# Reordering the front end: adaLN weight loads, modulation products, activation transposes and the first two projection tiles

A Trainium2 kernel in raw Bass, reviewed for correctness before it was run.

## The reference

~~~python
import functools
import jax, jax.numpy as jnp
from jax import lax
import numpy as np
D_MODEL = 1024
BATCH = 1
SEQ = 512
DEPTH = 1
DEC_BATCH = 8
DEC_SEQ = 1
PAST_LEN = 256
PAGE_SIZE = 128
HEAD_DIM = 64
N_HEADS_A = 8
N_HEADS_B = 8
N_IDX_HEADS = 8
IDX_DIM = 64
TOPK_MAX = 256
D_FF = 4 * D_MODEL
Q_BLOCK = 128
FORGET_BIAS = 2.0
EPS = 1e-6
MASK_VALUE = -1e30
WIDTH_A = N_HEADS_A * HEAD_DIM
WIDTH_B = N_HEADS_B * HEAD_DIM
IN_SIZES = (WIDTH_A, WIDTH_A, WIDTH_A, WIDTH_B, WIDTH_B, WIDTH_B, N_IDX_HEADS * IDX_DIM, IDX_DIM, N_IDX_HEADS, N_HEADS_B, D_MODEL, D_MODEL)
D_IN = 3 * WIDTH_A + 3 * WIDTH_B + N_IDX_HEADS * IDX_DIM + IDX_DIM + N_IDX_HEADS + N_HEADS_B + 2 * D_MODEL
kernel_name = 'hybrid_dsa_fox_decode_step'
def rms_norm(x, g):
    xf = x.astype(jnp.float32)
    y = xf * lax.rsqrt(jnp.mean(xf * xf, axis=-1, keepdims=True) + EPS)
    return (y * g.astype(jnp.float32)).astype(x.dtype)
def topk_count(n_keys):
    return max(1, min(TOPK_MAX, n_keys // 4))
def alibi_slopes():
    return jnp.exp2(-8.0 * jnp.arange(1, N_HEADS_A + 1, dtype=jnp.float32) / N_HEADS_A)
def take_rows(a, idx):
    return jax.vmap(lambda ab, ib: ab[ib])(a, idx)
def project(h, w_in, b_forget, g_qa, g_ka, g_qb, g_kb):
    B, T, _ = h.shape
    z = h @ w_in
    cuts = [int(i) for i in np.cumsum(IN_SIZES)[:-1]]
    qa, ka, va, qb, kb, vb, qi, ki, wi, fl, ga, gb = jnp.split(z, cuts, axis=-1)
    heads = lambda a, n: a.reshape(B, T, n, HEAD_DIM)
    qa = rms_norm(heads(qa, N_HEADS_A), g_qa)
    ka = rms_norm(heads(ka, N_HEADS_A), g_ka)
    va = heads(va, N_HEADS_A)
    qb = rms_norm(heads(qb, N_HEADS_B), g_qb)
    kb = rms_norm(heads(kb, N_HEADS_B), g_kb)
    vb = heads(vb, N_HEADS_B)
    qi = qi.reshape(B, T, N_IDX_HEADS, IDX_DIM)
    wi = wi * (N_IDX_HEADS ** -0.5)
    logf = jax.nn.log_sigmoid((fl + b_forget).astype(jnp.float32)).astype(h.dtype)
    return qa, ka, va, qb, kb, vb, qi, ki, wi, logf, ga, gb
def index_scores(qi, wi, ki, qpos, kpos):
    s = jnp.einsum('bthd,bsd->bths', qi, ki).astype(jnp.float32) * (IDX_DIM ** -0.5)
    s = jnp.einsum('bths,bth->bts', jax.nn.relu(s), wi.astype(jnp.float32))
    return jnp.where(kpos[None, None, :] <= qpos[None, :, None], s, MASK_VALUE)
def sparse_attend(q, k_sel, v_sel, qpos, sel):
    logits = jnp.einsum('bthd,btkhd->bhtk', q, k_sel).astype(jnp.float32) * (HEAD_DIM ** -0.5)
    dist = (qpos[None, :, None] - sel).astype(jnp.float32)
    logits = logits - alibi_slopes()[None, :, None, None] * dist[:, None]
    logits = jnp.where((dist >= 0)[:, None], logits, MASK_VALUE)
    p = jax.nn.softmax(logits, axis=-1).astype(v_sel.dtype)
    return jnp.einsum('bhtk,btkhd->bthd', p, v_sel)
def forget_attend(q, k, v, Fq, Fk, qpos, kpos):
    logits = jnp.einsum('bthd,bshd->bhts', q, k).astype(jnp.float32) * (HEAD_DIM ** -0.5)
    logits = logits + (jnp.transpose(Fq, (0, 2, 1))[:, :, :, None] - jnp.transpose(Fk, (0, 2, 1))[:, :, None, :])
    logits = jnp.where((kpos[None, :] <= qpos[:, None])[None, None], logits, MASK_VALUE)
    p = jax.nn.softmax(logits, axis=-1).astype(v.dtype)
    return jnp.einsum('bhts,bshd->bthd', p, v)
def prompt_mix(qa, ka, va, qb, kb, vb, qi, ki, wi, logf):
    B, S = qa.shape[:2]
    n_blk = S // Q_BLOCK
    k_top = topk_count(S)
    pos = jnp.arange(S)
    F = jnp.cumsum(logf.astype(jnp.float32), axis=1)
    def blocks(a):
        return jnp.moveaxis(a.reshape(B, n_blk, Q_BLOCK, *a.shape[2:]), 1, 0)
    def one_block(args):
        qa_b, qi_b, wi_b, qb_b, F_b, qpos = args
        scores = index_scores(qi_b, wi_b, ki, qpos, pos)
        _, sel = lax.top_k(scores, k_top)
        oa_b = sparse_attend(qa_b, take_rows(ka, sel), take_rows(va, sel), qpos, sel)
        ob_b = forget_attend(qb_b, kb, vb, F_b, F, qpos, pos)
        return oa_b, ob_b
    oa, ob = lax.map(one_block, (blocks(qa), blocks(qi), blocks(wi), blocks(qb), blocks(F), pos.reshape(n_blk, Q_BLOCK)))
    unblock = lambda a: jnp.moveaxis(a, 0, 1).reshape(B, S, *a.shape[3:])
    return unblock(oa), unblock(ob)
def sample_mix(layer, cache_k_a, cache_v_a, cache_k_idx, cache_k_b, cache_v_b, cache_logf_b, page_table,
               qa, ka, va, qb, kb, vb, qi, ki, wi, logf):
    DB, T = qa.shape[:2]
    page = cache_k_a.shape[2]
    past = page_table.shape[1] * page
    L = past + T
    qpos = past + jnp.arange(T)
    kpos = jnp.arange(L)
    def paged_rows(pool):
        return pool[layer, page_table].reshape(DB, past, *pool.shape[3:])
    def gather_selected(pool, new, sel):
        in_past = sel < past
        ps = jnp.minimum(sel, past - 1)
        phys = jax.vmap(lambda pt, i: pt[i])(page_table, ps // page)
        rows_past = pool[layer, phys, ps % page]
        rows_new = take_rows(new, jnp.clip(sel - past, 0, T - 1))
        return jnp.where(in_past[..., None, None], rows_past, rows_new)
    ki_all = jnp.concatenate([paged_rows(cache_k_idx), ki], axis=1)
    scores = index_scores(qi, wi, ki_all, qpos, kpos)
    _, sel = lax.top_k(scores, topk_count(L))
    oa = sparse_attend(qa, gather_selected(cache_k_a, ka, sel), gather_selected(cache_v_a, va, sel), qpos, sel)
    kb_all = jnp.concatenate([paged_rows(cache_k_b), kb], axis=1)
    vb_all = jnp.concatenate([paged_rows(cache_v_b), vb], axis=1)
    F = jnp.cumsum(jnp.concatenate([paged_rows(cache_logf_b), logf], axis=1).astype(jnp.float32), axis=1)
    ob = forget_attend(qb, kb_all, vb_all, F[:, past:], F, qpos, kpos)
    return oa, ob
def run_layer(x, c, mix, w_ada, b_ada, g_norm1, w_in, b_forget, g_qa, g_ka, g_qb, g_kb,
              w_o_a, w_o_b, w_out, g_norm2, w_up, w_down):
    B, T, _ = x.shape
    mod = (jax.nn.silu(c) @ w_ada + b_ada)[:, None, :]
    shift1, scale1, gate1, shift2, scale2, gate2 = jnp.split(mod, 6, axis=-1)
    h = rms_norm(x, g_norm1) * (1.0 + scale1) + shift1
    qa, ka, va, qb, kb, vb, qi, ki, wi, logf, ga, gb = project(h, w_in, b_forget, g_qa, g_ka, g_qb, g_kb)
    oa, ob = mix(qa, ka, va, qb, kb, vb, qi, ki, wi, logf)
    merged = (jax.nn.sigmoid(ga) * (oa.reshape(B, T, WIDTH_A) @ w_o_a)
              + jax.nn.sigmoid(gb) * (ob.reshape(B, T, WIDTH_B) @ w_o_b))
    x = x + gate1 * (merged @ w_out)
    h2 = rms_norm(x, g_norm2) * (1.0 + scale2) + shift2
    x = x + gate2 * (jnp.square(jax.nn.relu(h2 @ w_up)) @ w_down)
    return x, (ka, va, ki, kb, vb, logf)
def setup_inputs(seed: int = 0) -> dict:
    key = jax.random.key(seed)
    ks = jax.random.split(key, 32)
    n_pages = PAST_LEN // PAGE_SIZE
    n_pool = (5 * DEC_BATCH * n_pages) // 4
    f32 = jnp.float32
    nrm = lambda k, shape, s=1.0: (s * jax.random.normal(k, shape)).astype(f32)
    gain = lambda k, shape: (1.0 + 0.05 * jax.random.normal(k, shape)).astype(f32)
    x_prompt = nrm(ks[0], (BATCH, SEQ, D_MODEL))
    x_sample = nrm(ks[1], (DEC_BATCH, DEC_SEQ, D_MODEL))
    cache_k_a = nrm(ks[2], (DEPTH, n_pool, PAGE_SIZE, N_HEADS_A, HEAD_DIM))
    cache_v_a = nrm(ks[3], (DEPTH, n_pool, PAGE_SIZE, N_HEADS_A, HEAD_DIM))
    cache_k_idx = nrm(ks[4], (DEPTH, n_pool, PAGE_SIZE, IDX_DIM))
    cache_k_b = nrm(ks[5], (DEPTH, n_pool, PAGE_SIZE, N_HEADS_B, HEAD_DIM))
    cache_v_b = nrm(ks[6], (DEPTH, n_pool, PAGE_SIZE, N_HEADS_B, HEAD_DIM))
    cache_logf_b = jax.nn.log_sigmoid(FORGET_BIAS + jax.random.normal(ks[7], (DEPTH, n_pool, PAGE_SIZE, N_HEADS_B))).astype(f32)
    page_table = jax.random.permutation(ks[8], n_pool)[:DEC_BATCH * n_pages].reshape(DEC_BATCH, n_pages).astype(jnp.int32)
    c_prompt = nrm(ks[9], (BATCH, D_MODEL))
    c_sample = nrm(ks[10], (DEC_BATCH, D_MODEL))
    w_ada = nrm(ks[11], (DEPTH, D_MODEL, 6 * D_MODEL), 0.5 * D_MODEL ** -0.5)
    b_ada = nrm(ks[12], (DEPTH, 6 * D_MODEL), 0.02)
    g_norm1 = gain(ks[13], (DEPTH, D_MODEL))
    w_in = nrm(ks[14], (DEPTH, D_MODEL, D_IN), D_MODEL ** -0.5)
    b_forget = (FORGET_BIAS + 0.1 * jax.random.normal(ks[15], (DEPTH, N_HEADS_B))).astype(f32)
    g_qa = gain(ks[16], (DEPTH, HEAD_DIM))
    g_ka = gain(ks[17], (DEPTH, HEAD_DIM))
    g_qb = gain(ks[18], (DEPTH, HEAD_DIM))
    g_kb = gain(ks[19], (DEPTH, HEAD_DIM))
    w_o_a = nrm(ks[20], (DEPTH, WIDTH_A, D_MODEL), WIDTH_A ** -0.5)
    w_o_b = nrm(ks[21], (DEPTH, WIDTH_B, D_MODEL), WIDTH_B ** -0.5)
    w_out = nrm(ks[22], (DEPTH, D_MODEL, D_MODEL), D_MODEL ** -0.5)
    g_norm2 = gain(ks[23], (DEPTH, D_MODEL))
    w_up = nrm(ks[24], (DEPTH, D_MODEL, D_FF), D_MODEL ** -0.5)
    w_down = nrm(ks[25], (DEPTH, D_FF, D_MODEL), D_FF ** -0.5)
    return {'x_prompt': x_prompt, 'x_sample': x_sample,
            'cache_k_a': cache_k_a, 'cache_v_a': cache_v_a, 'cache_k_idx': cache_k_idx,
            'cache_k_b': cache_k_b, 'cache_v_b': cache_v_b, 'cache_logf_b': cache_logf_b,
            'page_table': page_table, 'c_prompt': c_prompt, 'c_sample': c_sample,
            'w_ada': w_ada, 'b_ada': b_ada, 'g_norm1': g_norm1, 'w_in': w_in, 'b_forget': b_forget,
            'g_qa': g_qa, 'g_ka': g_ka, 'g_qb': g_qb, 'g_kb': g_kb,
            'w_o_a': w_o_a, 'w_o_b': w_o_b, 'w_out': w_out,
            'g_norm2': g_norm2, 'w_up': w_up, 'w_down': w_down}
def reference(x_prompt, x_sample, cache_k_a, cache_v_a, cache_k_idx, cache_k_b, cache_v_b, cache_logf_b,
              page_table, c_prompt, c_sample, w_ada, b_ada, g_norm1, w_in, b_forget, g_qa, g_ka, g_qb, g_kb,
              w_o_a, w_o_b, w_out, g_norm2, w_up, w_down):
    y_p, y_s = x_prompt, x_sample
    states_p, states_s = [], []
    for l in range(DEPTH):
        lw = (w_ada[l], b_ada[l], g_norm1[l], w_in[l], b_forget[l], g_qa[l], g_ka[l], g_qb[l], g_kb[l],
              w_o_a[l], w_o_b[l], w_out[l], g_norm2[l], w_up[l], w_down[l])
        y_p, st_p = run_layer(y_p, c_prompt, prompt_mix, *lw)
        mix_s = functools.partial(sample_mix, l, cache_k_a, cache_v_a, cache_k_idx, cache_k_b, cache_v_b,
                                  cache_logf_b, page_table)
        y_s, st_s = run_layer(y_s, c_sample, mix_s, *lw)
        states_p.append(st_p)
        states_s.append(st_s)
    k_a_p, v_a_p, k_idx_p, k_b_p, v_b_p, logf_p = (jnp.stack(s) for s in zip(*states_p))
    k_a_s, v_a_s, k_idx_s, k_b_s, v_b_s, logf_s = (jnp.stack(s) for s in zip(*states_s))
    return (y_p, y_s, k_a_p, v_a_p, k_idx_p, k_b_p, v_b_p, logf_p, k_a_s, v_a_s, k_idx_s, k_b_s, v_b_s, logf_s)
_drawn_inputs = setup_inputs
def setup_inputs(seed=0):
    import zlib
    import numpy as np
    out = dict(_drawn_inputs(seed))
    spreads = {}
    factors = {'cache_logf_b': 3.36, 'g_qa': 8.0, 'g_qb': 27.516, 'g_norm2': 2.673}
    for name, (base, spread) in spreads.items():
        noise = np.random.default_rng([zlib.crc32(name.encode()), seed]).standard_normal(out[name].shape)
        drawn = base * np.exp(spread * noise) if base else spread * noise
        out[name] = __import__('jax').numpy.asarray(drawn.astype(out[name].dtype))
    for name, factor in factors.items():
        out[name] = (out[name] * factor).astype(out[name].dtype)
    return out
~~~

## The kernel before

This version passed the check below.

Parts that the change does not touch are left out, as marked.

~~~python
from contextlib import ExitStack
import numpy as np
import concourse.bass as bass
from concourse import mybir
ALU = mybir.AluOpType
ACT = mybir.ActivationFunctionType
F32 = mybir.dt.float32
F32R = mybir.dt.float32r
I32 = mybir.dt.int32
AX_X = mybir.AxisListType.X
P = 128
DM = 1024
SEQ = 512
NS = 8
T = SEQ + NS
HALF = T - SEQ // 2
CUT = [0, SEQ // 2, T]
H = 8
HD = 64
NCH = DM // P
QB = SEQ // P
PAGE = 128
NPAGE = 2
PAST = PAGE * NPAGE
L = PAST + 1
TOPK_P = 128
TOPK_S = L // 4
EPS = 1e-6
MASK = -1e30
TAKEN = -3e38
QK_SCALE = HD ** -0.5
SLOPES = [2.0 ** (-8.0 * (h + 1) / H) for h in range(H)]
QA, KA, VA, QBC, KBC, VBC, QI, KI, WI, FL, GA, GB = np.cumsum(
    [0, 512, 512, 512, 512, 512, 512, 512, 64, 8, 8, 1024]).tolist()
N_PAIRS = 8
T_SMALL, T_QI = 0, 1
T_PAIR = T_QI + 4
SLOTS = 8
HALVES_AT = [0, 1, 2, 3, 5, 7]
FIRST_HALF_AT = [4, 6]
T_GATE = T_PAIR + 3 * N_PAIRS
T_WO = T_GATE + 2 * NCH
T_MLP = T_WO + 2 * NCH
RAW = 4
SPL = 2
ADA_BLOCKS = 4
ADA_ORDER = [0, 2, 1, 3] + list(range(4, 12))
ADA_AT = [(p, s) for p in range(6) for s in range(0 if p in (1, 4) else 2, 4)]
N_H = NCH + 2
KEPT = list(range(T_WO + NCH + SPL, T_MLP)) + [T_MLP + 2, T_MLP + 3]
N_KEPT = NCH - SPL
W_OUT_DONE = 2 * (T_WO + NCH)
ROW_FL = 96
SHIFT2, SCALE2 = 24, 32
SIDE = [(1, 6), (1, 7), (2, 6), (2, 7),
# ... lines 56 to 58 left out
N_UNITS_S = 2 * NS
POOL_KEYS = [0, 1, 2, 3, 4, 5, 6, 7]
DVE_KEYS = [8, 9, 10, 11, 12, 13, 14, 15]
POOL_KEYS_AT = [(6, 5), (6, 7), (7, 0), (7, 2), (7, 3), (7, 5), (7, 6), (8, 0)]
DVE_KEYS_AT = [(8, 7), (9, 0), (9, 1), (9, 2), (9, 3)]
SUMS_AT = [(6, 7), (7, 0), (7, 1), (7, 3), (7, 4), (7, 6), (7, 7), (8, 1), (9, 0), (9, 0), (9, 1), (9, 2), (9, 3)]
PAGES_AT = [(6, 2), (6, 2), (6, 2), (7, 0), (7, 1), (7, 2), (7, 4), (7, 5), (7, 7), (8, 0), (8, 2), (8, 7), (8, 7), (9, 1), (9, 3)]
QUERY_AT = [(6, 3), (6, 3), (6, 6), (7, 0), (7, 1), (7, 3), (7, 4), (7, 6), (8, 4), (8, 4), (8, 7), (8, 7), (9, 1), (9, 1), (9, 3)]
INDEX_PAGES_AT = [(0, n // 2) for n in range(16)]
BATCHES_AT = [10, 11, 13, 14]
# ... lines 69 to 96 left out
def layer(nc, a):
    ctx = ExitStack()
    with ctx:
        def sem(name):
            return ctx.enter_context(nc.semaphore(name))
# ... lines 102 to 203 left out
        vbuf = [sb(f"vbuf{j}", [P, NPAGE, SEQ], F32, v_at)[0]
                for j, v_at in enumerate((dist_at, dist_at + 4096, at, at + 4096, at + 8192, kv0_at, place["at"], place["at"] + 4096))]
        assert place["at"] + 8192 <= nc.sbuf_usable_end
        assert dist_at + 8192 <= abias_at and at + 12288 <= padb_at + 8192
        kept_hi, _, at = sb("kept_hi", [P, N_KEPT, NCH, P], F32R, rows_at + 1536)
        kept_lo, _, at = sb("kept_lo", [P, N_KEPT, NCH, P], F32R, at)
# ... lines 210 to 217 left out
        assert at2 <= nc.sbuf_usable_end, (at2, nc.sbuf_usable_end)
        ada, _, e1 = sb("ada", [P, ADA_BLOCKS, NCH, SEQ], F32, o_at)
        x_tok, _, e1 = sb("x_tok", [P, QB, DM], F32, e1)
        x_stok, _, e1 = sb("x_stok", [NS, DM], F32, e1)
# ... lines 222 to 240 left out
        assert e2 <= e1
        part = [sb(f"part{j}", [P, 2, SEQ], F32, at)[0] for j, at in enumerate((pad_at, padb_at, padb_at + 4096, e1))]
        nrm0, _, e1 = sb("nrm0", [P, 2, SEQ], F32, e1)
        assert e1 <= ts_end
        rs_diag2, _, e1 = sb("rs_diag2", [P, QB + 1, P], F32, base + 25376)
        nacc, _, e1 = sb("nacc", [P, T], F32, e1)
        nrm, _, e1 = sb("nrm", [P, 2, T], F32, e1)
        nsm, _, e1 = sb("nsm", [P, NCH, NS], F32, e1)
        del e1
        zsm, _, e2 = sb("zsm", [P, T], F32, base)
        assert e2 <= base + 4096
        lf, _, e2 = sb("lf", [P, 4, T], F32, fd_at)
        assert e2 <= fd_at + 5 * 4 * SEQ
        bank = [ctx.enter_context(nc.psum_tensor(f"bank{i}", [P, SEQ], F32)) for i in range(8)]
        negf_d = nc.dram_tensor("negf_d", (H, SEQ), F32).ap()
        q_d = nc.dram_tensor("q_d", (2, NS, SEQ), F32).ap()
        wi_d = nc.dram_tensor("wi_d", (NS, H), F32).ap()
        small_landed = sem("small_landed")
        c_landed = sem("c_landed")
        x_landed = [sem("x_landed0"), sem("x_landed1")]
        xs_landed = sem("xs_landed")
        ada_landed = [sem(f"ada_landed{i}") for i in range(ADA_BLOCKS)]
        sq_act = sem("sq_act")
        sq_dve = sem("sq_dve")
        rs0_ready = sem("rs0_ready")
        diag_ready = sem("diag_ready")
        rs_spread = sem("rs_spread")
        rs_all_ready = sem("rs_all_ready")
        xn_dve = sem("xn_dve")
        xs_dve = sem("xs_dve")
        raw_landed = [sem(f"raw_landed{i}") for i in range(RAW)]
        fbc_landed = [sem("fbc_landed0"), sem("fbc_landed1")]
        consts = sem("consts")
        zeroed = sem("zeroed")
        vec_done = sem("vec_done")
        vec_ready = sem("vec_ready")
        cond_ready = sem("cond_ready")
        xt_done = sem("xt_done")
        xt_act = sem("xt_act")
        xt_dve = sem("xt_dve")
        sq_ready = sem("sq_ready")
        sq_used = sem("sq_used")
# ... lines 283 to 289 left out
        part_used = sem("part_used")
        mod_done = sem("mod_done")
        mod_row_ready = sem("mod_row_ready")
        mod_turned = sem("mod_turned")
# ... lines 294 to 388 left out
        w_in_v = a["w_in"][0].rearrange("(k p) n -> p k n", p=P)
        ada_v = a["w_ada"][0].rearrange("(k p) n -> p k n", p=P)
        def tile_dmas(i):
            dst = raw[:, i % RAW]
# ... lines 393 to 411 left out
        N_SMALL = 13
        X_BANK = [0, 1, 4, 5, 0, 1, 4, 5]
# ... lines 414 to 419 left out
        ITERATIONS = [(p, s) for p in range(N_PAIRS + 1) for s in range(SLOTS)] + [(N_PAIRS + 1, s) for s in range(5)]
        N_UNITS = N_PAIRS * 2 * QB
        SAMPLE_POWERS = [(5, 7), (6, 1), (8, 2), (8, 4)]
        K_BACK = 6
# ... lines 424 to 442 left out
            else:
                engine.wait_ge(prod_dve, DVE_KEYS.index(n) + 1)
        def wait_keys(engine, n):
            engine.wait_ge(kv_landed[n % 3], 16 * NPAGE * (n // 3 + 1))
            engine.wait_ge(qbc_landed[n % 2], 16 * (n // 2 + 1))
        block = ctx.enter_context(nc.Block())
        @block.sync
        def _(sp):
            def small(dst, src):
                sp.dma_start(dst, src).then_inc(small_landed, 16)
            x_p = a["x_prompt"][0].rearrange("(t p) n -> p t n", p=P)
            for g in range(2):
                sp.dma_start(x_tok[:, 2 * g:2 * g + 2, :], x_p[:, 2 * g:2 * g + 2, :]).then_inc(x_landed[g], 16)
            def load_ada(t):
                b = ADA_ORDER[t]
                sp.dma_start(ada[:, t], ada_v[:, :, b * SEQ:(b + 1) * SEQ]).then_inc(ada_landed[t], 16)
            def load(i):
                if i == T_SMALL:
                    sp.wait_ge(zeroed, 1)
                if i >= RAW:
                    sp.wait_ge(lo_ready, i - RAW + 1)
                for dst, src in tile_dmas(i):
                    sp.dma_start(dst, src).then_inc(raw_landed[i % RAW], 16)
            load_ada(0)
            load_ada(1)
            load(0)
            load(1)
            load_ada(2)
            load_ada(3)
            load(2)
            for half in range(2):
                small(g_col[64 * half:64 * half + 64, 0:1], a["g_qb"][0].rearrange("(d o) -> d o", o=1))
                small(g_col[64 * half:64 * half + 64, 1:2], a["g_qa"][0].rearrange("(d o) -> d o", o=1))
                small(g_col[64 * half:64 * half + 64, 2:3], a["g_kb"][0].rearrange("(d o) -> d o", o=1))
                small(g_col[64 * half:64 * half + 64, 3:4], a["g_ka"][0].rearrange("(d o) -> d o", o=1))
            small(gk_row[:, 0, :], a["g_kb"][0].partition_broadcast(P))
            small(gk_row[:, 1, :], a["g_ka"][0].partition_broadcast(P))
            small(bforget[ROW_FL:ROW_FL + H, :], a["b_forget"][0].rearrange("(d o) -> d o", o=1))
            small(gq_row[:, 0, :], a["g_qb"][0].partition_broadcast(NS))
            small(gq_row[:, 1, :], a["g_qa"][0].partition_broadcast(NS))
            sp.dma_start(page_row[:, :], a["page_table"].rearrange("(o b) n -> o (b n)", o=1)).then_inc(pages_landed, 16)
            load(3)
            sp.wait_ge(pages_landed, 16)
# ... lines 486 to 488 left out
            def load_part(h):
                if h >= 2:
                    sp.wait_ge(part_used, h - 1)
                n = ADA_BLOCKS + h // 2
                for j in range(2 * h, 2 * h + 2):
                    if j == 3:
                        sp.wait_ge(cond_kept, 1)
                    sp.dma_start(part[j % 4][:, :, :], ada_v[:, 2 * (j % 4):2 * (j % 4) + 2, n * SEQ:(n + 1) * SEQ]).then_inc(part_landed[j % 4], 16)
            load_part(0)
            load_part(1)
# ... lines 499 to 553 left out
            for p, s in ITERATIONS:
                if s == 0 and p < 4:
                    if p >= 2:
                        sp.wait_ge(lg_ready, 8 * (p - 1))
# ... lines 558 to 564 left out
                for i in range(NS * NPAGE):
                    if INDEX_PAGES_AT[i] == (p, s):
                        load_index_page(i)
                if s == K_BACK + 1 and p < N_PAIRS:
                    m, c = pair_mixer(p)
                    sp.wait_ge(tok_ready, p + 1)
                    dst = a[["k_b_p", "k_a_p"][m]][0, 0].rearrange("(t p) h d -> p t (h d)", p=P)
                    sp.dma_start(dst[:, :, c * P:(c + 1) * P], tok[:, 1, :].rearrange("p (t c) -> p t c", t=QB)).then_inc(k_stored, 16)
                if s == 1 and 1 <= p <= N_PAIRS:
                    m, c = pair_mixer(p - 1)
                    sp.wait_ge(v_ready, p)
# ... lines 576 to 642 left out
        def _(pool):
# ... lines 644 to 699 left out
            def power(n):
# ... lines 701 to 703 left out
                pool.tensor_tensor(rs8[:, :], ms8[:, :], neghalf[:, :], ALU.pow).then_inc(rstd_tok, 1)
            def rest_w(i):
                pool.wait_ge(lo_ready, i)
                pool.wait_ge(hi_ready, i + 1)
# ... lines 708 to 715 left out
            for p, s in ITERATIONS:
                if s == 0 and 1 <= p <= 5:
                    pool.wait_ge(masks_made, min(2 * p, 9))
                if p:
                    for i in split_at(p, s):
                        rest_w(i)
                if p < N_PAIRS and s in (2, 4):
                    power(2 * p + s // 2 - 1)
                if p == 0 and s in (3, 5, 7):
                    qb = s // 2
                    pool.wait_ge(idx_sum, H * qb)
# ... lines 727 to 743 left out
        @block.tensor
        def _(pe):
            mm, tr = nc.tensor.matmul, nc.tensor.transpose
            def warm(n, bk=3):
                for _ in range(n):
                    mm(bank[bk][:, 0:P], ident[:, :], ident[:, :], start=True, stop=True)
            def turn_x(j, ts=range(QB)):
                if ts[0] == 0:
                    if j >= 4:
                        pe.wait_ge([xt_act, xt_dve][j % 2], (j - 4) // 2 + 1)
                for t in ts:
                    last = tr(bank[X_BANK[j]][:, t * P:(t + 1) * P], x_tok[:, t, j * P:(j + 1) * P], ident[:, :])
                if ts[-1] == QB - 1:
                    last = tr(bank[6][:, 8 * j:8 * j + 8], x_stok[:, j * P:(j + 1) * P], ident[0:NS, 0:NS])
                    last.then_inc(xt_done, 1)
            def mod_product(t):
                if t >= 2:
                    pe.wait_ge(mod_row_ready, t - 1)
                pe.wait_ge(ada_landed[t], 16)
                for r in range(2):
                    for j in range(4):
                        last = mm(bank[2 + t % 2][32 * j:32 * j + 32, :], cond_t[:, 4 * r + j, :], ada[:, t, 4 * r + j, :],
                                  start=r == 0, stop=r == 1)
                last.then_inc(mod_done, 1)
            def mod_turn(u):
                pe.wait_ge(mod_row_ready, u + 1)
                if u:
                    pe.wait_ge(mod_ready, u)
                for q in range(4):
                    last = mm(bank[7][:, 192 + 36 * u + 9 * q:192 + 36 * u + 9 * q + 9], mod_row[:, u % 2, q * P:(q + 1) * P], fold[:, :],
                              start=True, stop=True)
                last.then_inc(mod_turned, 1)
            pe.wait_ge(consts, 1)
            warm(20)
            pe.wait_ge(x_landed[0], 16)
            for j in range(4):
                turn_x(j, range(2))
            warm(8)
            pe.wait_ge(c_landed, 16 * 5)
            tr(bank[7][:, 0:64], vec_rows[:, :], ident[0:64, 0:64])
            for j in range(NCH):
                last = tr(bank[7][:, 64 + 9 * j:73 + 9 * j], cond[:, j * P:(j + 1) * P], ident[0:9, 0:9])
            last.then_inc(vec_done, 1)
            pe.wait_ge(xs_landed, 16)
            pe.wait_ge(x_landed[1], 16)
            for j in range(4):
                turn_x(j, range(2, QB))
            warm(8)
            pe.wait_ge(cond_ready, 1)
            mod_product(0)
            warm(8)
            pe.wait_ge(diag_ready, 1)
            for t in range(QB):
                mm(bank[3][:, t * P:(t + 1) * P], ones[:, :], rs_diag[:, t, :], start=True, stop=True)
            mm(bank[7][:, 136:136 + NS], ones[0:NS, :], rs_diag[0:NS, QB, 0:NS], start=True, stop=True).then_inc(rs_spread, 1)
            pe.wait_ge(rs_all_ready, 1)
            mod_turn(0)
            mod_product(1)
            turn_x(4)
            turn_x(5)
            mod_turn(1)
            turn_x(6)
            turn_x(7)
            warm(8)
            def token_sums(half, src, col):
                for t in range(2 * half, 2 * half + 2):
                    last = mm(bank[2][:, col + t:col + t + 1], src[:, t * P:(t + 1) * P], ones[:, 0:1], start=True, stop=True)
                if half:
                    last = mm(bank[2][0:NS, col + QB:col + QB + 1], src[:, SEQ:T], ones[:, 0:1], start=True, stop=True)
                return last
            def norm_sums(half):
                pe.wait_ge(sq_used, (NCH - 2) * (half + 1))
                token_sums(half, nacc[:, :], 0)
                pe.wait_ge(sq_ready, NCH * (half + 1))
                token_sums(half, nrm[:, (NCH - 1) % 2, :], 8).then_inc(sums_done, 1)
            def spread_roots(half):
                pe.wait_ge(diag2_ready, half + 1)
                for t in range(2 * half, 2 * half + 2):
                    last = mm(bank[3][:, t * P:(t + 1) * P], ones[:, :], rs_diag2[:, t, :], start=True, stop=True)
                if half:
                    last = mm(bank[6][:, 0:NS], ones[0:NS, :], rs_diag2[0:NS, QB, 0:NS], start=True, stop=True)
                last.then_inc(rs_spread2, 1)
            def half_tile(i, half, out, ks=range(NCH), src=(h_hi, h_lo), k0=0, first=True, last=True):
                cols = slice(CUT[half], CUT[half + 1])
                hi, lo = parts(i)
                for k in ks:
                    x_h, x_l = src[0][:, k0 + k, cols], src[1][:, k0 + k, cols]
                    mm(out, hi[:, k, :], x_h, start=first and k == ks[0], stop=False)
                    mm(out, hi[:, k, :], x_l, start=False, stop=False)
                    end = mm(out, lo[:, k, :], x_h, start=False, stop=last and k == ks[-1])
                return end
            def first_tiles():
                def chunk(tile_, k):
                    pe.wait_ge(h_lo_ready, k + 2)
                    for half in range(2):
                        half_tile(tile_, half, half_bank(half + 4 * par(tile_), half), ks=[k], first=k == 0, last=False)
                pe.wait_ge(hi_ready, 1)
                pe.wait_ge(lo_ready, 1)
                for k in range(4):
                    chunk(0, k)
                    warm(2)
                mod_product(2)
                mod_product(3)
                pe.wait_ge(hi_ready, 2)
                pe.wait_ge(lo_ready, 2)
                pe.wait_ge(xt_dve, 4)
                chunk(1, 0)
                chunk(1, 1)
                mod_turn(2)
                mod_turn(3)
                chunk(1, 2)
                chunk(1, 3)
                warm(6)
                for k in range(4, NCH):
                    pe.wait_ge(h_lo_ready, k + 2 + k // 4)
                    for tile_ in range(2):
                        for half in range(2):
                            last = half_tile(tile_, half, half_bank(half + 4 * par(tile_), half), ks=[k], first=False, last=k == NCH - 1)
                            if k == NCH - 1:
                                last.then_inc(proj_done, 1)
            def project(i, half, ks=range(NCH)):
                if ks[0] == 0:
                    if half == 0:
                        pe.wait_ge(hi_ready, i + 1)
                        pe.wait_ge(lo_ready, i + 1)
                    if i >= 1:
                        before = i - 1 if par(i - 1) == par(i) else i - 2
                        pe.wait_ge(act_evac, act_evac_value(before, half))
                end = half_tile(i, half, half_bank(half + 4 * par(i), half), ks, first=ks[0] == 0, last=ks[-1] == NCH - 1)
                if ks[-1] == NCH - 1:
                    end.then_inc(proj_done, 1)
            def mod_part(h):
# ... lines 876 to 879 left out
                elif h % 2 == 0:
                    pe.wait_ge(mod_ready, ADA_BLOCKS + h // 2)
                    pe.wait_ge(back_read, 2 * p)
                    before = sum(at[0] < p for at in SIDE)
# ... lines 884 to 891 left out
            def mod_turn_part(n):
                pe.wait_ge(mod_row_ready, ADA_BLOCKS + n + 1)
                for q in range(4):
                    last = mm(bank[3][:, 9 * q:9 * q + 9], mod_row[:, 0, q * P:(q + 1) * P], fold_p[:, :], start=True, stop=True)
# ... lines 896 to 898 left out
            def scores(U):
# ... lines 900 to 904 left out
                for hh in range(2):
                    rows = slice(64 * hh, 64 * hh + 64)
                    mm(bank[4 + hh][:, 0:width(qb)], q_fm[rows, p % 2, qb * P:(qb + 1) * P],
                       k_fm[rows, p % 2, 0:width(qb)], start=True, stop=True).then_inc(s_done, 1)
# ... lines 909 to 916 left out
            def values(U):
# ... lines 918 to 923 left out
                for kb in range(qb + 1):
                    for hh in range(2):
                        rows = slice(64 * hh, 64 * hh + 64)
                        last = mm(bank[7][rows, qb * P:(qb + 1) * P], v_tok[:, p % 2, kb, rows],
                                  p_t[:, qb % 2, hh, kb, :], start=kb == 0, stop=kb == qb)
                last.then_inc(pv_done, 1)
            def to_tokens(p, kd):
# ... lines 931 to 936 left out
                else:
                    pe.wait_ge(tok_read, 2 * p + kd)
                before = max([e + 1 for e in range(0, len(SIDE), 2) if SIDE[e][0] < p or (kd == 2 and SIDE[e][0] == p)], default=0)
                if before:
                    pe.wait_ge(side_read, before)
# ... lines 942 to 944 left out
            def to_features(p, kd):
                pe.wait_ge(tok_read, 2 * p + kd + 1)
                if p == 0 and kd == 0:
                    pe.wait_ge(smt_ready, 1)
                if 2 * p + kd >= 1:
                    pe.wait_ge(back_read, 2 * p + kd)
                if kd == 0:
                    pe.wait_ge(mod_ready, ADA_BLOCKS + sum(at[0] <= p for at in ADA_AT) // 2)
                for t in range(QB):
                    last = tr(bank[3][:, t * P:(t + 1) * P], tok[:, kd, t * P:(t + 1) * P], ident[:, :])
                last.then_inc(back_done, 1)
            def index_scores(n):
# ... lines 957 to 959 left out
                for hh in range(2):
                    rows = slice(64 * hh, 64 * hh + 64)
                    mm(bank[4 + n % 4 + hh][:, 0:width(qb)], q_idx[rows, h // 2, qb * P:(qb + 1) * P], ki2[rows, 0:width(qb)],
                       start=True, stop=True).then_inc(idx_done, 1)
# ... lines 964 to 1006 left out
            for p, s in ITERATIONS:
                U = SLOTS * (p - 1) + s
# ... lines 1009 to 1122 left out
            for half in range(2):
                for m in range(NCH):
# ... lines 1125 to 1141 left out
                    if (half, m) == (1, 2):
                        spread_roots(0)
            def up_half(b, half, ks=range(NCH)):
                i = T_MLP + b
                end = half_tile(i, half, half_bank(half + 4 * (i % 2), half), ks, first=ks[0] == 0, last=ks[-1] == NCH - 1)
# ... lines 1147 to 1212 left out
        def _(act):
            A = nc.scalar.activation
# ... lines 1215 to 1236 left out
            A(vec_t[:, :], bank[7][:, 0:64], ACT.Copy).then_inc(vec_ready, 1)
            def store_x(j):
                act.wait_ge(xt_done, j + 1)
                A(x_t[:, j, 0:SEQ], bank[X_BANK[j]][:, :], ACT.Copy).then_inc(xt_act, 1)
            store_x(0)
            store_x(2)
            def square(half, m):
                act.wait_ge(dve_evac, 2 * NCH + NCH * half + m + 1)
                if m >= 3 or (half, m) == (1, 2):
                    act.wait_ge(sq_used, (NCH - 2) * half + max(m - 2, 0))
                if (half, m) == (1, 1):
                    act.wait_ge(sums_done, 1)
                cols = slice(CUT[half], CUT[half + 1])
                A(nrm[:, m % 2, cols] if m else nacc[:, cols], x_t[:, m, cols], ACT.Square).then_inc(sq_ready, 1)
            act.wait_ge(cond_ready, 1)
# ... lines 1252 to 1254 left out
            def mod_rows(t):
                act.wait_ge(mod_done, t + 1)
                if t >= 2:
                    act.wait_ge(mod_turned, t - 1)
# ... lines 1259 to 1262 left out
            def round_up(half, j):
                act.wait_ge(scaled_ready, (NCH + 1) * half + j + 1)
                cols = slice(SEQ // 2 * half, SEQ // 2 * half + SEQ // 2)
                A(h_hi[:, j, cols], scaled[:, j % 4, :], ACT.Identity, bias=mod_t[:, SHIFT2 + j, 0:1]).then_inc(up_hi, 1)
            def round_up_samples():
                act.wait_ge(scaled_ready, NCH + 1)
                A(h_hi[:, :, SEQ:T], nsm[:, :, :], ACT.Copy).then_inc(up_hi, 1)
            def round_w(i):
                act.wait_ge(raw_landed[i % RAW], landed_value(i))
                if T_MLP <= i < T_MLP + 4:
                    act.wait_ge(proj_done, W_OUT_DONE + NCH + (i - T_MLP) + 1)
                elif T_MLP + 4 <= i < T_MLP + 6:
                    act.wait_ge(proj_done, 2 * T_MLP + i - T_MLP + 1)
                elif i in KEPT:
                    act.wait_ge(proj_done, 2 * T_WO)
                elif i > SPL:
                    act.wait_ge(proj_done, 2 * (i - SPL + 1))
                A(parts(i)[0], raw[:, i % RAW], ACT.Copy).then_inc(hi_ready, 1)
            mod_rows(0)
            act.wait_ge(raw_landed[0], landed_value(0))
            link(A(raw[:, 0, :, ROW_FL:ROW_FL + H], raw[:, 0, :, FL - KI:GA - KI], ACT.Copy))
            round_w(0)
            mod_rows(1)
            store_x(4)
            store_x(6)
            round_w(1)
            for f in range(2):
                if f == 1:
                    mod_rows(2)
                    mod_rows(3)
                cs = slice(4 * f, 4 * f + 4)
                act.wait_ge(nf_ready, 5 * f + 1)
                A(h_hi[:, cs, SEQ:T], nsm0[:, cs, :], ACT.Copy).then_inc(h_hi_ready, 1)
                for j in range(4 * f, 4 * f + 4):
                    round_chunk(nrm0, j, 5 * f + j % 4 + 2)
            act.wait_ge(xt_done, NCH)
            round_w(2)
            def store_z(p, kd, half):
                m, c = pair_mixer(p)
                i = T_PAIR + 3 * p + kd
                act.wait_ge(proj_done, 2 * i + half + 1)
                if half == 0:
                    if p >= 1:
                        act.wait_ge(tok_done, 3 * (p - 1) + kd + 1)
# ... lines 1307 to 1369 left out
            def mod_rows_part(n):
                act.wait_ge(part_used, 2 * n + 2)
                act.wait_ge(mod_turned, ADA_BLOCKS + n)
                A(mod_row[:, 0, :], bank[3][:, :], ACT.Copy).then_inc(mod_row_ready, 1)
            def side_store(e):
# ... lines 1375 to 1385 left out
            for i in range(T_PAIR):
# ... lines 1387 to 1397 left out
                if i:
                    round_w(i + 2)
                if i == 1:
                    act.wait_ge(sm_ready, 1)
                    rows = slice(ROW_FL, ROW_FL + H)
                    link(A(lf[rows, 2, :], lf[rows, 1, :], ACT.Exp, scale=-1.0))
                    A(lf[rows, 3, :], lf[rows, 2, :], ACT.Ln, bias=1.0).then_inc(lf_step, 1)
# ... lines 1405 to 1408 left out
            for p, s in ITERATIONS:
                U = SLOTS * (p - 1) + s
# ... lines 1411 to 1564 left out
        def _(dve):
            steps = [0]
            def link(ins):
                steps[0] += 1
                ins.then_inc(dve_self, 1)
                dve.wait_ge(dve_self, steps[0])
            def store_x(j):
                dve.wait_ge(xt_done, j + 1)
                dve.tensor_copy(x_t[:, j, 0:SEQ], bank[X_BANK[j]][:, :]).then_inc(xt_dve, 1)
            def store_xs(f):
                cs = slice(4 * f, 4 * f + 4)
                dve.wait_ge(xt_done, 4 * f + 4)
                dve.tensor_copy(x_t[:, cs, SEQ:T], bank[6][:, 32 * f:32 * f + 32].rearrange("p (j c) -> p j c", c=NS)).then_inc(xs_dve, 1)
            def scale_x(j):
                dve.tensor_tensor(xn[:, j, :], x_t[:, j, :], rs_all[:, :], ALU.mult).then_inc(xn_dve, 1)
            dve.wait_ge(consts, 2)
            for t in range(2):
                dve.wait_ge(x_landed[t], 16)
                dve.tensor_tensor_reduce(squares[:, 3 + t, :], x_tok[:, 2 * t + 1, :], x_tok[:, 2 * t + 1, :], 1.0, 0.0, ALU.mult, ALU.add,
                                         ms0[:, 2 * t + 1:2 * t + 2]).then_inc(sq_dve, 1)
            store_x(1)
            dve.wait_ge(sq_act, 3)
            dve.wait_ge(sq_dve, 2)
            dve.tensor_scalar(ms0[:, 0:QB + 1], ms0[:, 0:QB + 1], 1.0 / DM, EPS, ALU.mult, ALU.add).then_inc(sq_dve, 1)
            dve.wait_ge(vec_ready, 1)
            dve.tensor_tensor(cond_t[:, :, 0:9], bank[7][:, 64:136].rearrange("p (k c) -> p k c", c=9),
                              sig[:, :].rearrange("p (k c) -> p k c", c=9), ALU.mult).then_inc(cond_ready, 1)
            store_x(3)
            store_xs(0)
            dve.wait_ge(rs0_ready, 1)
# ... lines 1595 to 1597 left out
            def norm_mean(half):
                ts = slice(2 * half, 2 * half + 2)
                dve.wait_ge(sums_done, half + 1)
                link(dve.tensor_scalar(m8b[:, ts], bank[2][:, 8 + 2 * half:10 + 2 * half], 1.0 / DM, EPS, ALU.mult, ALU.add))
# ... lines 1602 to 1616 left out
            dve.wait_ge(rs_all_ready, 1)
            dve.wait_ge(xt_act, 2)
            dve.wait_ge(xt_dve, 2)
            dve.wait_ge(xs_dve, 1)
            for j in range(4):
                scale_x(j)
            def mod_add(t):
                at = slice(4 * ADA_ORDER[t], 4 * ADA_ORDER[t] + 4)
                dve.wait_ge(mod_turned, t + 1)
                dve.tensor_tensor(mod_t[:, at, :], bank[7][:, 192 + 36 * t:228 + 36 * t].rearrange("p (q c) -> p q c", c=9),
                                  vec_t[:, at].unsqueeze(2).to_broadcast([P, 4, 9]), ALU.add).then_inc(mod_ready, 1)
            def mod_add_part(n):
                at = slice(4 * ADA_ORDER[ADA_BLOCKS + n], 4 * ADA_ORDER[ADA_BLOCKS + n] + 4)
                dve.wait_ge(mod_turned, ADA_BLOCKS + n + 1)
                dve.tensor_tensor(mod_t[:, at, :], bank[3][:, 0:36].rearrange("p (q c) -> p q c", c=9),
                                  vec_t[:, at].unsqueeze(2).to_broadcast([P, 4, 9]), ALU.add).then_inc(mod_ready, 1)
            def rest_h(src, j, value):
                dve.wait_ge(h_hi_ready, value)
                dve.tensor_tensor(h_lo[:, j, 0:SEQ], src[:, j % 2, 0:SEQ], h_hi[:, j, 0:SEQ].bitcast(F32),
                                  ALU.subtract).then_inc(h_lo_ready, 1)
            def first_half(f):
                cs, hs = slice(4 * f, 4 * f + 4), slice(8 + 4 * f, 12 + 4 * f)
                at = 5 * f
                dve.wait_ge(mod_ready, 2 * f + 2)
# ... lines 1641 to 1671 left out
            def scale_up(half, j):
                cols = slice(SEQ // 2 * half, SEQ // 2 * half + SEQ // 2)
                if j == 0:
                    dve.wait_ge(rs_spread2, half + 1)
                if j >= 4:
                    dve.wait_ge(up_lo, (NCH + 1) * half + j - 3)
                dve.scalar_tensor_tensor(out=scaled[:, j % 4, :], in0=x_t[:, j, cols], scalar=amul[:, j, 0:1], in1=bank[3][:, cols],
                                         op0=ALU.mult, op1=ALU.mult).then_inc(scaled_ready, 1)
            def rest_up(half, j):
                cols = slice(SEQ // 2 * half, SEQ // 2 * half + SEQ // 2)
                dve.wait_ge(scaled_ready, (NCH + 1) * half + j + 1)
                dve.wait_ge(up_hi, (NCH + 1) * half + j + 1)
                dve.scalar_tensor_tensor(out=h_lo[:, j, cols], in0=scaled[:, j % 4, :], scalar=mod_t[:, SHIFT2 + j, 0:1],
                                         in1=h_hi[:, j, cols].bitcast(F32), op0=ALU.add, op1=ALU.subtract).then_inc(up_lo, 1)
            def rest_w(i):
                dve.wait_ge(hi_ready, i + 1)
                dve.tensor_tensor(parts(i)[1], raw[:, i % RAW], parts(i)[0].bitcast(F32), ALU.subtract).then_inc(lo_ready, 1)
            mod_add(0)
            rest_w(0)
            store_x(5)
            mod_add(1)
            dve.wait_ge(xn_dve, 4)
            first_half(0)
            rest_w(1)
            store_x(7)
            store_xs(1)
            dve.wait_ge(xt_act, 4)
            dve.wait_ge(xt_dve, 4)
            dve.wait_ge(xs_dve, 2)
            for j in range(4, NCH):
                scale_x(j)
            mod_add(2)
            mod_add(3)
            dve.wait_ge(xn_dve, NCH)
            first_half(1)
            rest_w(2)
            dve.wait_ge(small_landed, 16 * N_SMALL)
            dve.wait_ge(gq_consts, 1)
            dve.scalar_tensor_tensor(out=gq[:, 0:1], in0=gq_scale[:, 0:1], scalar=g_col[:, 2:3], in1=g_col[:, 0:1],
                                     op0=ALU.mult, op1=ALU.mult)
            dve.scalar_tensor_tensor(out=gq[:, 1:5], in0=gq_scale[:, 1:5], scalar=g_col[:, 3:4], in1=g_col[:, 1:2].to_broadcast([P, 4]),
                                     op0=ALU.mult, op1=ALU.mult)
            def index_sum(n):
                qb, h = 1 + n // H, n % H
                w = width(qb)
# ... lines 1717 to 1725 left out
            def top_round(r):
                rounds = TOPK_P // 8
                blocks = (1, 3) if r < rounds else (2,)
                views = [(sel[:, sel_at[qb]:sel_at[qb] + width(qb)], top8) for qb, top8 in zip(blocks, (m8, m8b))]
                dve.wait_ge(sel_ready, 3)
                done = steps[0]
                for blk, top8 in views:
                    dve.max(out=top8[:, :], in_=blk).then_inc(dve_self, 1)
                for n, (blk, top8) in enumerate(views):
                    dve.wait_ge(dve_self, done + n + 1)
                    dve.match_replace(out=blk, in_to_replace=top8[:, :], in_values=blk, imm_value=TAKEN).then_inc(dve_self, 1)
                steps[0] += 2 * len(views)
                dve.wait_ge(dve_self, steps[0])
                if r % rounds == rounds - 1:
                    for (blk, _), qb in zip(views, blocks):
                        w = width(qb)
                        link(dve.tensor_scalar(blk, blk, TAKEN, 1.0, ALU.is_equal, ALU.subtract))
                        last = dve.scalar_tensor_tensor(out=blk, in0=blk, scalar=-MASK, in1=dist[:, SEQ - w:SEQ],
                                                        op0=ALU.mult, op1=ALU.add)
                        if r == 2 * rounds - 1:
                            last.then_inc(masks_made, 1)
                            dve.wait_ge(masks_made, 9)
# ... lines 1748 to 1829 left out
            def own_index():
# ... lines 1831 to 1835 left out
                link(dve.tensor_reduce(srow[:, PAST:L], s8[:, 11, :], AX_X, ALU.add))
            def top_s(rounds, last):
                for _ in range(rounds):
                    link(dve.max(out=m8[0:NS, :], in_=srow[:, :]))
# ... lines 1840 to 1845 left out
            SAMPLE_STEPS = {
# ... lines 1847 to 1886 left out
            for p, s in ITERATIONS:
                U = SLOTS * (p - 1) + s
# ... lines 1889 to 2135 left out
_OUTS = [("y_p", (1, SEQ, DM)), ("y_s", (NS, 1, DM))] + [
    (name + group, (1, *lead, *shape)) for group, lead in (("_p", (1, SEQ)), ("_s", (NS, 1)))
    for name, shape in (("k_a", (H, HD)), ("v_a", (H, HD)), ("k_idx", (HD,)), ("k_b", (H, HD)), ("v_b", (H, HD)), ("logf", (H,)))]
def kernel(**inputs):
# ... lines 2140 to 2145 left out
    for name, value in inputs.items():
        v = _np.ascontiguousarray(value)
        arrays[f"in_{name}"] = v
        aps[name] = nc.dram_tensor(f"in_{name}", v.shape, _mybir.dt.from_np(v.dtype), kind="ExternalInput").ap()
    for name, shape in _OUTS:
        aps[name] = nc.dram_tensor(f"out_{name}", shape, F32, kind="ExternalOutput").ap()
# ... lines 2152 to 2155 left out
~~~

## The change

The change removes stalls from the opening phase by rearranging when each engine handles the transposes, the modulation rows and the first weight tiles. The fourth w_ada block arrives as two DMAs with a semaphore each, so the first round of its product can run before the second half lands. The remaining x transposes move ahead of the second modulation product, and the ACT and DVE evacuations follow them. The modulation products and turns are interleaved with the chunks of the first two projection tiles, with the warm-up matmuls redistributed to match.

~~~diff
--- before.py
+++ after.py
@@ -258,9 +258,9 @@
         small_landed = sem("small_landed")
         c_landed = sem("c_landed")
         x_landed = [sem("x_landed0"), sem("x_landed1")]
         xs_landed = sem("xs_landed")
-        ada_landed = [sem(f"ada_landed{i}") for i in range(ADA_BLOCKS)]
+        ada_landed = [sem(f"ada_landed{i}") for i in range(ADA_BLOCKS + 1)]
         sq_act = sem("sq_act")
         sq_dve = sem("sq_dve")
         rs0_ready = sem("rs0_ready")
         diag_ready = sem("diag_ready")
@@ -454,9 +454,10 @@
             for g in range(2):
                 sp.dma_start(x_tok[:, 2 * g:2 * g + 2, :], x_p[:, 2 * g:2 * g + 2, :]).then_inc(x_landed[g], 16)
             def load_ada(t):
                 b = ADA_ORDER[t]
-                sp.dma_start(ada[:, t], ada_v[:, :, b * SEQ:(b + 1) * SEQ]).then_inc(ada_landed[t], 16)
+                for r, ks in enumerate([slice(0, 4), slice(4, NCH)] if t == 3 else [slice(0, NCH)]):
+                    sp.dma_start(ada[:, t, ks], ada_v[:, ks, b * SEQ:(b + 1) * SEQ]).then_inc(ada_landed[t + r], 16)
             def load(i):
                 if i == T_SMALL:
                     sp.wait_ge(zeroed, 1)
                 if i >= RAW:
@@ -465,10 +466,10 @@
                     sp.dma_start(dst, src).then_inc(raw_landed[i % RAW], 16)
             load_ada(0)
             load_ada(1)
             load(0)
+            load_ada(2)
             load(1)
-            load_ada(2)
             load_ada(3)
             load(2)
             for half in range(2):
                 small(g_col[64 * half:64 * half + 64, 0:1], a["g_qb"][0].rearrange("(d o) -> d o", o=1))
@@ -755,17 +756,18 @@
                     last = tr(bank[X_BANK[j]][:, t * P:(t + 1) * P], x_tok[:, t, j * P:(j + 1) * P], ident[:, :])
                 if ts[-1] == QB - 1:
                     last = tr(bank[6][:, 8 * j:8 * j + 8], x_stok[:, j * P:(j + 1) * P], ident[0:NS, 0:NS])
                     last.then_inc(xt_done, 1)
-            def mod_product(t):
-                if t >= 2:
+            def mod_product(t, rounds=(0, 1)):
+                if t >= 2 and rounds[0] == 0:
                     pe.wait_ge(mod_row_ready, t - 1)
-                pe.wait_ge(ada_landed[t], 16)
-                for r in range(2):
+                for r in rounds:
+                    pe.wait_ge(ada_landed[t + r if t == 3 else t], 16)
                     for j in range(4):
                         last = mm(bank[2 + t % 2][32 * j:32 * j + 32, :], cond_t[:, 4 * r + j, :], ada[:, t, 4 * r + j, :],
                                   start=r == 0, stop=r == 1)
-                last.then_inc(mod_done, 1)
+                if rounds[-1] == 1:
+                    last.then_inc(mod_done, 1)
             def mod_turn(u):
                 pe.wait_ge(mod_row_ready, u + 1)
                 if u:
                     pe.wait_ge(mod_ready, u)
@@ -790,22 +792,22 @@
                 turn_x(j, range(2, QB))
             warm(8)
             pe.wait_ge(cond_ready, 1)
             mod_product(0)
-            warm(8)
             pe.wait_ge(diag_ready, 1)
             for t in range(QB):
                 mm(bank[3][:, t * P:(t + 1) * P], ones[:, :], rs_diag[:, t, :], start=True, stop=True)
             mm(bank[7][:, 136:136 + NS], ones[0:NS, :], rs_diag[0:NS, QB, 0:NS], start=True, stop=True).then_inc(rs_spread, 1)
+            turn_x(4)
+            turn_x(5)
             pe.wait_ge(rs_all_ready, 1)
             mod_turn(0)
-            mod_product(1)
-            turn_x(4)
-            turn_x(5)
-            mod_turn(1)
             turn_x(6)
             turn_x(7)
-            warm(8)
+            mod_product(1)
+            warm(6, 2)
+            mod_turn(1)
+            warm(20)
             def token_sums(half, src, col):
                 for t in range(2 * half, 2 * half + 2):
                     last = mm(bank[2][:, col + t:col + t + 1], src[:, t * P:(t + 1) * P], ones[:, 0:1], start=True, stop=True)
                 if half:
@@ -838,19 +840,23 @@
                     for half in range(2):
                         half_tile(tile_, half, half_bank(half + 4 * par(tile_), half), ks=[k], first=k == 0, last=False)
                 pe.wait_ge(hi_ready, 1)
                 pe.wait_ge(lo_ready, 1)
-                for k in range(4):
-                    chunk(0, k)
-                    warm(2)
+                pe.wait_ge(xt_act, 4)
+                pe.wait_ge(xt_dve, 4)
+                chunk(0, 0)
+                warm(2)
+                chunk(0, 1)
                 mod_product(2)
-                mod_product(3)
+                chunk(0, 2)
+                chunk(0, 3)
+                mod_turn(2)
+                mod_product(3, (0,))
                 pe.wait_ge(hi_ready, 2)
                 pe.wait_ge(lo_ready, 2)
-                pe.wait_ge(xt_dve, 4)
                 chunk(1, 0)
+                mod_product(3, (1,))
                 chunk(1, 1)
-                mod_turn(2)
                 mod_turn(3)
                 chunk(1, 2)
                 chunk(1, 3)
                 warm(6)
@@ -1278,17 +1284,17 @@
                 elif i > SPL:
                     act.wait_ge(proj_done, 2 * (i - SPL + 1))
                 A(parts(i)[0], raw[:, i % RAW], ACT.Copy).then_inc(hi_ready, 1)
             mod_rows(0)
+            store_x(4)
+            store_x(6)
             act.wait_ge(raw_landed[0], landed_value(0))
             link(A(raw[:, 0, :, ROW_FL:ROW_FL + H], raw[:, 0, :, FL - KI:GA - KI], ACT.Copy))
             round_w(0)
             mod_rows(1)
-            store_x(4)
-            store_x(6)
-            round_w(1)
             for f in range(2):
                 if f == 1:
+                    round_w(1)
                     mod_rows(2)
                     mod_rows(3)
                 cs = slice(4 * f, 4 * f + 4)
                 act.wait_ge(nf_ready, 5 * f + 1)
@@ -1686,20 +1692,21 @@
             def rest_w(i):
                 dve.wait_ge(hi_ready, i + 1)
                 dve.tensor_tensor(parts(i)[1], raw[:, i % RAW], parts(i)[0].bitcast(F32), ALU.subtract).then_inc(lo_ready, 1)
             mod_add(0)
-            rest_w(0)
             store_x(5)
-            mod_add(1)
-            dve.wait_ge(xn_dve, 4)
-            first_half(0)
-            rest_w(1)
             store_x(7)
             store_xs(1)
+            rest_w(0)
             dve.wait_ge(xt_act, 4)
             dve.wait_ge(xt_dve, 4)
             dve.wait_ge(xs_dve, 2)
-            for j in range(4, NCH):
+            scale_x(4)
+            mod_add(1)
+            dve.wait_ge(xn_dve, 5)
+            first_half(0)
+            rest_w(1)
+            for j in range(5, NCH):
                 scale_x(j)
             mod_add(2)
             mod_add(3)
             dve.wait_ge(xn_dve, NCH)
~~~

## The check

The check is the build for the chip, then a run in the instruction-level simulator with its race detector on. The run must end, and the outputs must be finite and agree with the reference within bounds. The ways it can end:

A. it passes
B. a data race: two accesses to the same memory (SBUF, PSUM or DRAM) that nothing orders, a PSUM bank conflict among them
C. a semaphore race: a wait that different increments can meet, or an increment or clear that is not ordered with a wait and can change what the wait sees
D. deadlock or hang: instructions wait on each other for ever, whether the build finds the cycle, the simulator stops, or the run times out
E. NaN or inf turns up in an output or on the way
F. wrong values: finite, but they differ from the reference by more than the check allows
G. a read of memory that was never written or still holds another tile's data, or an access out of bounds
H. the build refuses the kernel: no space, an operand or instruction that the hardware rules do not allow, or a check of the builder such as low-precision accumulation
I. the chip stops the program with an error

## The review, before the run

**Split load of block 3.** `load_ada(3)` issues two DMAs over disjoint `ks`, incrementing `ada_landed[3]` and `ada_landed[4]`. The list now has `ADA_BLOCKS + 1` = 5 entries. `mod_product` waits `ada_landed[t + r if t == 3 else t]`, giving index 3 for r=0 and 4 for r=1. Each semaphore has one DMA and one threshold of 16. `mod_done` fires only if `rounds[-1] == 1`, so it still counts 1 to 4.

**Open accumulation group in bank 3.** Round 0 of product 3 sets `start`, then `chunk(1, 0)` runs, then round 1 accumulates. By its bank arguments and the old waits, the chunk goes to banks 4 and 5. No `warm` falls between the rounds. The next `warm(6)` follows `mod_turn(3)`, whose wait `mod_row_ready` ≥ 4 means ACT has read bank 3.

**Bank 3 earlier.** The root spread writes it, and `mod_product(1)` still comes after `rs_all_ready`. `warm(20)` follows `mod_turn(1)`, which waits `mod_row_ready` ≥ 2. `warm(6, 2)` writes bank 2 after `mod_turn(0)` waited `mod_row_ready` ≥ 1, so product 0 has been evacuated.

**Banks 0, 1, 4, 5.** `turn_x(4..7)` keeps its waits on `xt_act` or `xt_dve` of 1, 1, 2, 2. The new waits `xt_act` ≥ 4 and `xt_dve` ≥ 4 before `chunk(0, 0)` cover all four evacuations. The old single `xt_dve` wait is subsumed.

**Bank 6, the least trusted place.** `turn_x(4)` now writes its sample columns before `rs_all_ready`, while `store_xs(0)` reads the same bank. No direct wait on `xs_dve` exists. PE has already waited `diag_ready`. DVE runs `store_xs(0)` before `dve.wait_ge(rs0_ready, 1)`, and the omitted lines that follow appear to build the diagonals and raise `diag_ready`. DVE order then closes this. The old version probably relied on the same chain, since its intervening waits came from ACT or a DMA.

**Bank 7.** `mod_turn(0)` stays behind `rs_all_ready`. Each later turn waits `mod_ready` ≥ u, so DVE has finished the previous columns. The two `mod_row` slots are protected by `mod_turned` ≥ t−1.

**Deadlock trace.**
- ACT `mod_rows(0)` needs `mod_done` 1, which comes early.
- `store_x(4)` and `store_x(6)` need `xt_done` 5 and 7. PE reaches 7 after `mod_turn(0)`, which needs only `mod_rows(0)`.
- DVE `store_x(7)` and `store_xs(1)` need `xt_done` 8, which PE reaches before `mod_product(1)`.
- PE `mod_turn(1)` needs `mod_rows(1)`, which sits behind `round_w(0)` and therefore only behind a DMA. It also needs `mod_add(0)`.
- DVE `mod_add(1)` follows, then `first_half(0)`, paired with ACT's f=0 chunks. ACT then does `round_w(1)` and DVE does `rest_w(1)`, in matching order.
- PE `mod_turn(2)` needs `mod_rows(2)`, which follows `mod_product(2)`. ACT `mod_rows(3)` waits for round 1, which needs `lo_ready` 2 from `rest_w(1)`, already reachable. `mod_turn(3)` needs `mod_add(2)`, fed by `mod_turned` 3.
- No cycle remains.

**xn counts.** `scale_x(0..3)` gives 4, and `scale_x(4)` makes the new wait of 5. Chunks 5 to 7 reach `NCH` before `first_half(1)`. `scale_x(4)` follows `xt_act` ≥ 4, `xt_dve` ≥ 4 and `xs_dve` ≥ 2, so all of row 4 is present.

**Reused SBUF.** ACT still waits `xt_done` ≥ `NCH` before `round_w(2)`. `x_tok` is read earlier than before, so later overwrites gain slack. `part[3]` shares `nrm0`'s address under the unchanged `cond_kept` wait. Its producer is not shown, but all four `mod_product` calls still finish before the first `proj_done`.

**Numerics and legality.** The products, their order inside each group and the dtypes are unchanged. One extra semaphore is needed. The Trainium skill's overview gives 256 per core, and the total in use is not visible.

Chances: A 88%, B 4%, C 1%, D 2%, E 0.5%, F 1%, G 1%, H 2%, I 0.5%.
Forecast: A

## The result

The version passed the check. It also gave the right result on a Trainium2 chip.

## An earlier try

An earlier version of this change failed with a semaphore race:

~~~text
SemaphoreRace: PE (I-1762) waits for semaphore $108 ada_landed3 >= 16, which can be met by SP (I-184) (incremented it to 16) and also by SP (I-185) (incremented it to 32): on hardware the wait may pass after either.
~~~

From that version to this one:

~~~diff
--- before.py
+++ after.py
@@ -253,19 +253,19 @@
         assert e2 <= fd_at + 5 * 4 * SEQ
         bank = [ctx.enter_context(nc.psum_tensor(f"bank{i}", [P, SEQ], F32)) for i in range(8)]
         negf_d = nc.dram_tensor("negf_d", (H, SEQ), F32).ap()
         q_d = nc.dram_tensor("q_d", (2, NS, SEQ), F32).ap()
         wi_d = nc.dram_tensor("wi_d", (NS, H), F32).ap()
         small_landed = sem("small_landed")
         c_landed = sem("c_landed")
         x_landed = [sem("x_landed0"), sem("x_landed1")]
         xs_landed = sem("xs_landed")
-        ada_landed = [sem(f"ada_landed{i}") for i in range(ADA_BLOCKS)]
+        ada_landed = [sem(f"ada_landed{i}") for i in range(ADA_BLOCKS + 1)]
         sq_act = sem("sq_act")
         sq_dve = sem("sq_dve")
         rs0_ready = sem("rs0_ready")
         diag_ready = sem("diag_ready")
         rs_spread = sem("rs_spread")
         rs_all_ready = sem("rs_all_ready")
         xn_dve = sem("xn_dve")
         xs_dve = sem("xs_dve")
         raw_landed = [sem(f"raw_landed{i}") for i in range(RAW)]
@@ -449,20 +449,20 @@
         @block.sync
         def _(sp):
             def small(dst, src):
                 sp.dma_start(dst, src).then_inc(small_landed, 16)
             x_p = a["x_prompt"][0].rearrange("(t p) n -> p t n", p=P)
             for g in range(2):
                 sp.dma_start(x_tok[:, 2 * g:2 * g + 2, :], x_p[:, 2 * g:2 * g + 2, :]).then_inc(x_landed[g], 16)
             def load_ada(t):
                 b = ADA_ORDER[t]
-                for ks in [slice(0, 4), slice(4, NCH)] if t == 3 else [slice(0, NCH)]:
-                    sp.dma_start(ada[:, t, ks], ada_v[:, ks, b * SEQ:(b + 1) * SEQ]).then_inc(ada_landed[t], 16)
+                for r, ks in enumerate([slice(0, 4), slice(4, NCH)] if t == 3 else [slice(0, NCH)]):
+                    sp.dma_start(ada[:, t, ks], ada_v[:, ks, b * SEQ:(b + 1) * SEQ]).then_inc(ada_landed[t + r], 16)
             def load(i):
                 if i == T_SMALL:
                     sp.wait_ge(zeroed, 1)
                 if i >= RAW:
                     sp.wait_ge(lo_ready, i - RAW + 1)
                 for dst, src in tile_dmas(i):
                     sp.dma_start(dst, src).then_inc(raw_landed[i % RAW], 16)
             load_ada(0)
             load_ada(1)
@@ -755,19 +755,19 @@
                 for t in ts:
                     last = tr(bank[X_BANK[j]][:, t * P:(t + 1) * P], x_tok[:, t, j * P:(j + 1) * P], ident[:, :])
                 if ts[-1] == QB - 1:
                     last = tr(bank[6][:, 8 * j:8 * j + 8], x_stok[:, j * P:(j + 1) * P], ident[0:NS, 0:NS])
                     last.then_inc(xt_done, 1)
             def mod_product(t, rounds=(0, 1)):
                 if t >= 2 and rounds[0] == 0:
                     pe.wait_ge(mod_row_ready, t - 1)
                 for r in rounds:
-                    pe.wait_ge(ada_landed[t], 16 * (r + 1) if t == 3 else 16)
+                    pe.wait_ge(ada_landed[t + r if t == 3 else t], 16)
                     for j in range(4):
                         last = mm(bank[2 + t % 2][32 * j:32 * j + 32, :], cond_t[:, 4 * r + j, :], ada[:, t, 4 * r + j, :],
                                   start=r == 0, stop=r == 1)
                 if rounds[-1] == 1:
                     last.then_inc(mod_done, 1)
             def mod_turn(u):
                 pe.wait_ge(mod_row_ready, u + 1)
                 if u:
                     pe.wait_ge(mod_ready, u)
~~~

## Which parts matter

Each of these was run through the same check:

- the change without its part at lines 262 to 458 (from `ada_landed = [sem(f"ada_landed{i}") for i in range(ADA_BLOCKS)]`) of the kernel before: was refused by the build ("IndexError: list index out of range /   line 744, in layer: @block.tensor /   line 1003, in _: first_tiles()")
- the change without its part at lines 799 to 852 (from `pe.wait_ge(rs_all_ready, 1)`) of the kernel before: deadlocked ("DeadlockException: Deadlock detected! / simulate(): machine quiescent with 10 timeline(s) still parked — deadlock: /   core 0 I-1359: parked on SemWait { wait: SyncWait { sync_type: semaphore, id: 153, ant_name: Some("h_hi_ready"), wait_mode: sem_ge_imm, wait_value: Some(10), wait_reg: None }, receive_overhead_ns: 8 }")

## Why

**One semaphore per half of block 3.** `load_ada` now issues two DMAs for `t == 3`. They increment `ada_landed[3]` and `ada_landed[4]`, and round r of the product waits `ada_landed[t + r if t == 3 else t]` at 16. Each wait has exactly one DMA that can meet it.

The earlier try decides this place. It put both DMAs on `ada_landed3` and waited for 16, then 32. The detector reported that SP (I-184) and SP (I-185) could both meet the wait. The Trainium skill's page "DMA: Bandwidth & Descriptors" gives the hardware reason: engines of one DMA finish independently, so a later DMA's early increments can fill the count before the first has landed.

The try without the loader part shows that round 1 needs the fifth entry. The list kept four entries, and the build stopped with `IndexError: list index out of range` in `first_tiles()`, where round 1 asks for index 4.

**The engines' orders must move together.** ACT now runs `mod_rows(0)`, `store_x(4)`, `store_x(6)`, `round_w(0)`, `mod_rows(1)`. `store_x(6)` waits for `xt_done` 7, so `turn_x(6)` must come before anything on PE that needs `mod_rows(1)`. The new PE order gives this: `turn_x(6)` and `turn_x(7)` stand before `mod_product(1)` and `mod_turn(1)`.

The run without the PE part deadlocked. With PE's old order, `mod_turn(1)` stands before `turn_x(6)`. PE stops at `pe.wait_ge(mod_row_ready, u + 1)`, needing 2. The holder, `mod_rows(1)`, is on ACT behind `store_x(6)`. `store_x(6)` needs `turn_x(6)`, which is on PE behind `mod_turn(1)`. DVE then stops at `store_x(7)`, which needs `xt_done` 8.

This cycle is read from the code. The one parked instruction printed waits for `h_hi_ready` 10. ACT's printed increments of that semaphore come after the place where ACT is stuck, so the instruction looks like a bystander.

**The open sum in bank 3.** Between `mod_product(3, (0,))` and `mod_product(3, (1,))` the only matmuls on PE are those of `chunk(1, 0)`. No `warm` falls between them, although `warm` defaults to bank 3 with `start=True`. A default `warm` there would clear the written bits of the bank and write columns 0 to 127, so round 1 would add to the warm-up's output in those columns and overwrite round 0 in the rest (not run). The chunk's banks come from `half_bank`, whose body is left out.

**Warm-ups beside unread products.** After `mod_product(1)` fills bank 3, the code uses `warm(6, 2)`. Bank 2 is free because `mod_turn(0)` already waited for the first modulation row. The default bank would have overwritten product 1 before ACT copied it, or raced with the copy (not run). `warm(20)` may use bank 3, because `mod_turn(1)` waited for `mod_row_ready` 2.

**Transposed x before the first chunks.** The new waits `xt_act` 4 and `xt_dve` 4 before `chunk(0, 0)` cover all eight evacuations of banks 0, 1, 4 and 5. They may be redundant now, since `h_lo_ready`, whose raising calls are left out, appears to sit behind the same stores. That was not run.

**xn counts.** `scale_x(4)` moves before `first_half(0)`, and the wait rises from 4 to 5. The later loop starts at 5, so the total is still `NCH`.

**Not settled.** `turn_x(4)` now writes bank 6 earlier, while `store_xs(0)` reads that bank. The likely order runs through `diag_ready`, whose increment is not printed. The clean run shows that the detector found no fault there, but does not name the edge. No speed figure is shown.

## On a chip

This version also gave the right result on a Trainium2 chip, which the result states. One right result does not by itself show that every timing of the same waits is safe. For the split sum in bank 3, the Trainium skill's page "PSUM — Partial Sum Buffer" says that a start that clears another open group's written bits gives wrong numbers with no error, so on a chip only comparison with a reference would show such a slip.

## The review in hindsight

The forecast was right. Two steps carried it. "Each semaphore has one DMA and one threshold of 16" is exactly what the earlier try lacked. "PE reaches 7 after `mod_turn(0)`, which needs only `mod_rows(0)`" is the ordering whose absence deadlocked the run without the PE part.

One step was loose: "It also needs" aside, the review says that `mod_turn(1)` needs `mod_rows(1)`, "which sits behind `round_w(0)` and therefore only behind a DMA". On ACT, `round_w(0)` itself sits behind `store_x(4)` and `store_x(6)`, which wait for PE's transposes. As read from the code, that is the dependency that closed the cycle in the run with PE's old order. The review's earlier point about `xt_done` 5 and 7 covers it, so the conclusion stands, but the "only" is wrong.

The bank 6 argument was marked as resting on left-out lines, and it still does. The remark that the old version "probably relied on the same chain" stays a guess.

## What to carry to other kernels

When one load is split so that a consumer can start early, give each piece its own semaphore; counting 16 and then 32 on a shared one is a semaphore race when both DMAs can be in flight at once. When an evacuation is moved forward on one engine, check that the instruction filling its source stands ahead of every wait that needs what the evacuating engine does after it. A reordering spread over several engines is one change, and applying it to only some of them can deadlock.
